# A change to a kernel

A Trainium2 kernel in raw Bass. Each change is traced through the code before it is run; then its result is given, and at the end why.

## The inputs

From the reference program:

~~~python
D_MODEL = 1024
BATCH = 1
SEQ = 256
DEPTH = 2
N_META = 16
Q_BLOCK = 128
GROUP_HEAD_DIM = 64
D_MIX = D_MODEL
ATTN_HEADS = 8
ATTN_HEAD_DIM = 64
D_ATTN = ATTN_HEADS * ATTN_HEAD_DIM
D_CONV = D_MIX // 4
D_SC = D_MIX - D_ATTN - D_CONV
CONV_KERNEL = 31
SC_KERNEL = 3
D_FF = 2816
FFN_KERNEL = 3
RMS_EPS = 1e-6
LN_EPS = 1e-5
IN_SPLITS = (D_ATTN, D_ATTN, D_ATTN, ATTN_HEADS,
             D_CONV, D_CONV,
             D_SC, D_SC, D_SC)
D_IN = sum(IN_SPLITS)
NEG_INF = -1e30
DEPTH_2 = 1
GRID_W = 64
CTX_LEN = 256
M_HEADS = 8
M_QK_DIM = 64
M_V_DIM = 128
M_QK = M_HEADS * M_QK_DIM
M_V = M_HEADS * M_V_DIM
M_CHUNK = 64
H_HEADS = 8
H_K_DIM = 128
H_V_DIM = 128
H_K = H_HEADS * H_K_DIM
H_V = H_HEADS * H_V_DIM
H_CHUNK = 16
FFN_HIDDEN = 2816
N_MOD = 9
EPS = 1e-6
PROJ_SIZES = (M_QK, M_QK, M_V, M_V, 2 * M_HEADS, 2 * M_HEADS,
              H_K, 2 * H_K, H_V, H_V, D_MODEL, D_MODEL)
_drawn_inputs = setup_inputs
def setup_inputs(seed=0):
    out = dict(first_inputs(seed))
    for name, value in second_inputs(seed + 1).items():
        if name != "x":
            out[name + "_2"] = value
    return out
def setup_inputs(seed=0):
    import zlib
    import numpy as np
    out = dict(_drawn_inputs(seed))
    spreads = {}
    factors = {'a_ln_b': 4.203,
     'ada_b_2': 4.217,
     'ffn1_norm_2': 5.877,
     'mix_norm_2': 4.338,
     'mlstm_norm_2': 61.347,
     'hgrn_lb_logits_2': 8.0,
     'hgrn_norm_2': 8.0,
     'ffn2_norm_2': 5.898}
    for name, (base, spread) in spreads.items():
        noise = np.random.default_rng([zlib.crc32(name.encode()), seed]).standard_normal(out[name].shape)
        drawn = base * np.exp(spread * noise) if base else spread * noise
        out[name] = jnp.asarray(drawn.astype(out[name].dtype))
    for name, factor in factors.items():
        out[name] = (out[name] * factor).astype(out[name].dtype)
    return out
~~~

## The kernel

This version passes the check below. Parts that the changes do not touch are left out, as marked.

~~~python
import itertools
from contextlib import ExitStack
import numpy as np
import concourse.bass as bass
from concourse import mybir
F32 = mybir.dt.float32
U8 = mybir.dt.uint8
ALU = mybir.AluOpType
ACT = mybir.ActivationFunctionType
AX_X = mybir.AxisListType.X
P = 128
D = 1024
KD = D // P
META = 16
SEQ = 256
T1 = META + SEQ
LAYERS = 2
# ... lines 18 to 21 left out
FF = 2816
KF = FF // P
SLOTS = 4
SK = KF // 2
# ... lines 26 to 32 left out
C_PRE, C_POST, C_HEAD, C_FPRE, C_FPOST, C_DWB, C_LNG, C_LNB, C_DW = 0, 8, 16, 24, 32, 40, 42, 44, 46
# ... lines 34 to 37 left out
NPAR = C_BF + 1
# ... lines 39 to 49 left out
        self.eng, self.places = eng, places
        self.count = {}
    def now(self, sem):
        return self.count.get(sem.name, 0)
    def skip(self, sem, n=1):
        self.count[sem.name] = self.count.get(sem.name, 0) + n
    def next(self, sem, n=1):
        self.skip(sem, n)
        return self.now(sem)
    def inc(self, sem, n=1):
        self.skip(sem, n)
        return n
# ... lines 62 to 66 left out
class Semaphores:
    def __init__(self, new):
        self.order_act = new("order_act")
        self.order_dve = new("order_dve")
        self.order_pool = new("order_pool")
# ... lines 72 to 116 left out
        self.ysq = new("ysq")
        self.h_new = new("h_new")
        self.tsum = new("tsum")
        self.wsum = new("wsum")
        self.prod = new("prod")
        self.snap = new("snap")
        self.cg_in = new("cg_in")
        self.cg_act = new("cg_act")
        self.first_sums = new("first_sums")
# ... lines 126 to 131 stand in the diff
        self.sg = new("sg")
        self.hid = new("hid")
# ... lines 134 to 136 left out
        self.sqc = new("sqc")
        self.cstat = new("cstat")
# ... lines 139 to 145 left out
        self.x2_ready = new("x2_ready")
# ... lines 147 to 186 left out
        self.at = new("at")
# ... lines 188 to 199 left out
        self.land = [new(f"land{r}") for r in range(SLOTS)]
        self.half = [new(f"half{r}") for r in range(SLOTS)]
        self.done = [new(f"done{r}") for r in range(SLOTS)]
        self.free = [new(f"free{b}") for b in range(8)]
def first_and_second_block(nc, a, out):
    places = {}
    ctx = ExitStack()
    with ctx:
        def sb(name, shape, dt=F32):
            return ctx.enter_context(nc.sbuf_tensor(name, shape, dt))
        S = Semaphores(lambda name: ctx.enter_context(nc.semaphore(name)))
        bank = [ctx.enter_context(nc.psum_tensor(f"bank{b}", [P, 512], F32)) for b in range(8)]
        W = [sb(f"W{r}", [P, SK, SW]) for r in range(SLOTS)]
# ... lines 213 to 223 left out
        H2 = sb("H2", [P, KD, 2 * SEQ])
        U = sb("U", [P, KD, 2 * SEQ])
        SQ = sb("SQ", [P, KD, 2 * SEQ])
        RS = sb("RS", [P, 2 * SEQ])
        LNT = sb("LNT", [P, 2 * SEQ])
        PLs = [sb(f"PL{l}", [P, NPAR]) for l in range(LAYERS)]
# ... lines 230 to 234 left out
        GATE = sb("GATE", [P, 3, KD, 2])
# ... lines 236 to 239 left out
        tri = sb("tri", [P, 2, P])
# ... lines 241 to 247 stand in the diff
                self.at = 0
            def __call__(self, *shape):
                n = int(np.prod(shape))
# ... lines 251 to 258 left out
        cut = Cut()
        XT = cut(5, D)
        CR = cut(P)
        cut = Cut()
        HID = cut(KF, T1)
        UU = HID[:, KF - KD:KF, :]
        Y = cut(KD, T1)
        Z = cut(2, 4, T1)
        CZ = cut(4, T1)
# ... lines 268 to 273 stand in the diff
        QA = cut(HEADS, T1)
# ... lines 275 to 290 left out
        cut.at = 0
        SP = [cut(384) for _ in range(3)]
# ... lines 293 to 296 left out
        cut.at = 0
# ... lines 298 to 300 left out
        cut = Cut()
        HID2 = cut(KF, 2 * SEQ)
# ... lines 303 to 308 stand in the diff
        HG = cut(HEADS, SEQ)
        MRG = cut(HEADS, SEQ)
        cut.at -= HEADS * SEQ
# ... lines 312 to 330 left out
        cut.at = HEADS * SEQ
# ... lines 332 to 352 left out
        cut.at = ARENA_WORDS - 4 * SW
# ... lines 354 to 356 left out
        SN = H1[:, :, :].rearrange("p a b -> p (a b)")[:, 0:8 * SEQ].rearrange("p (b i n) -> p b i n", b=2, i=4)
        WS = [SQ[:, 4 * b:4 * b + 4, :].rearrange("p i (k m) -> p i k m", k=4) for b in range(2)]
        CHAIN = ((0, 1, 7), (2, 3, 4))
        def token_halves(v):
            return v.rearrange("p k (c n j) -> p k n c j", c=2, n=2)
        def all_tokens(h, c):
            return token_halves(U[:, 4 * h:4 * h + 4, :])[:, :, c]
        def layer_tokens(h, c):
# ... lines 365 to 370 stand in the diff
        HHT = SQ[:, 4:8, :].rearrange("p a b -> p (a b)").rearrange("p (a b) -> p a b", a=KD)
# ... lines 372 to 392 left out
        def _(eng):
# ... lines 394 to 499 left out
            for g in range(2):
# ... lines 501 to 506 stand in the diff
            for i in range(PAIRS):
# ... lines 508 to 535 left out
        def _(eng):
# ... lines 537 to 543 left out
            mm = eng.matmul
            def take(b):
                eng.wait_ge(S.free[b], p.next(S.free[b]))
            eng.wait_ge(S.x_in, p.next(S.x_in, 128))
            widths = (P, P, META, P, P)
            for n, (t, half) in enumerate((t, half) for t in range(5) for half in range(2)):
                b, w = 4 + n % 4, widths[t]
                take(b)
                for k in range(4):
                    kk = 4 * half + k
# ... lines 554 to 565 left out
            def slot_fm(r, rhs, n, k=KD, tiles=2, m=P, wait_u=False, ready=S.u):
                eng.wait_ge(S.land[r], p.next(S.land[r], 16))
                for t in range(tiles):
                    b = 2 * (r % 2) + t
                    take(b)
                    for kk in range(k):
                        if wait_u and t == 0:
                            eng.wait_ge(ready, p.now(ready) - (KD - 1 - kk))
                        last = mm(bank[b][0:m, 0:n], W[r][:, kk, t * P:t * P + m], rhs(kk), start=kk == 0, stop=kk == k - 1)
                    sem = S.done[r] if t == tiles - 1 else S.half[r]
# ... lines 576 to 607 stand in the diff
# ... lines 608 to 614 left out
            def ada_columns(o, q):
                eng.wait_ge(S.ada_rows, p.next(S.ada_rows))
                for n in range(4):
                    last = mm(o[:, 2 * n:2 * n + 2], AR[:, q % 2, n * P:(n + 1) * P], SEL[:, :], start=True, stop=True,
                              skip_group_check=True)
                return last
            def mean_square(n, b=4, ready=S.sqa, full=S.stat, src=None):
                take(b)
                eng.wait_ge(ready, p.next(ready))
                mm(bank[b][:, 0:n], mean_d[:, :], SQ[:, 0, 0:n] if src is None else src, start=True, stop=True).then_inc(full, p.inc(full))
# ... lines 625 to 666 left out
            for l in range(LAYERS):
# ... lines 668 to 817 left out
                slot_fm(0, u1, T1, wait_u=True, ready=S.us)
# ... lines 819 to 848 stand in the diff
                return U[:, kk, :]
            def square_sum(n):
                stat(SQ, n, True, 1, ready=S.x2_ready)
# ... lines 852 to 878 left out
            def ffn(rhs, n, slot, extra=None):
                if not extra:
                    p.skip(S.u, KD)
                for g in range(11):
# ... lines 883 to 885 left out
                    elif g:
                        if g == 1:
# ... lines 888 to 896 stand in the diff
                    if extra:
# ... lines 898 to 919 stand in the diff
# ... lines 920 to 963 left out
            def align():
                eng.wait_ge(S.gf, p.next(S.gf))
                take(6)
                for d in range(2):
                    r = slice(64 + 32 * d, 64 + 32 * d + HEADS)
                    last = mm(bank[6][32 * d:32 * d + HEADS, :], ident[r, r], GF[r, :], start=True, stop=True,
                              skip_group_check=True)
# ... lines 971 to 1011 left out
                def sums(h):
                    eng.wait_ge(S.e_ready, p.next(S.e_ready))
                    if h == 0:
                        eng.wait_ge(S.c0, p.next(S.c0))
                    take(6)
                    take(7)
                    r0 = DH * h
                    for d in range(2):
                        for t in range(2):
                            blocks = [(0, 0), (2, 1)][t:t + 1]
                            if (d, t) == (0, 1):
                                blocks = [(1, 0)] + blocks
                            if (d, t) == (1, 0):
                                blocks = [(1, 1)] + blocks
                            last = group(bank[6 + d][:, t * VW:(t + 1) * VW],
                                         [(QW[r0:r0 + DH, d, t * P:(t + 1) * P], C0[r0:r0 + DH, d, :])] +
                                         [(EE[:, h, 3 * d + b, :], MV[:, s, h, :]) for b, s in blocks])
                    last.then_inc(S.num_full, p.inc(S.num_full))
# ... lines 1030 to 1122 left out
            def context(par):
                eng.wait_ge(S.qr, p.next(S.qr))
                eng.wait_ge(S.kc, p.next(S.kc, 2))
                for h in range(2):
                    take(6 + h)
                    for s_ in range(2):
                        last = group(bank[6 + h][:, s_ * SEQ:(s_ + 1) * SEQ],
                                     [(KK[par][:, 1, d, h, s_ * P:(s_ + 1) * P], QF[:, 1 - d, h, :]) for d in range(2)])
                last.then_inc(S.ct_full, p.inc(S.ct_full))
# ... lines 1132 to 1185 left out
        def _(eng):
            p = Count(eng, places)
            def fill(v, x):
                eng.memset(v, x).then_inc(S.order_pool, p.inc(S.order_pool))
                eng.wait_ge(S.order_pool, p.now(S.order_pool))
# ... lines 1191 to 1241 left out
            for l in range(LAYERS):
# ... lines 1243 to 1275 left out
                for n in range(18):
                    r = (2 + n) % 4
# ... lines 1278 to 1289 stand in the diff
                for n, src in enumerate((NGM[r, :], G4[r, 2, :])):
# ... lines 1291 to 1302 left out
        def _(eng):
# ... lines 1304 to 1335 left out
            def prepare(c):
                for k in range(KD):
                    if c != C_PRE or l:
# ... lines 1339 to 1355 stand in the diff
                r = (r + 1) % 4
                eng.wait_ge(S.done[r], p.next(S.done[r]))
                act(AR[:, q % 2, :], bank[b][:, :], ACT.Copy).then_inc(S.ada_rows, p.inc(S.ada_rows))
# ... lines 1359 to 1363 left out
            for l in range(LAYERS):
# ... lines 1365 to 1414 left out
                def mixed(pair):
                    eng.wait_ge(S.yt_full, p.next(S.yt_full))
                    act(YC[:, pair, :], bank[7][:, 0:T1], ACT.Copy).then_inc(S.order_act, p.inc(S.order_act))
                    eng.wait_ge(S.order_act, p.now(S.order_act))
                    eng.sem_inc(S.free[7], 1)
# ... lines 1420 to 1491 left out
                def up(g, r, first=False):
                    if first:
                        p.skip(S.z_used)
                    else:
                        eng.wait_ge(S.z_used, p.next(S.z_used))
                        for s in range(2):
                            for t in range(2):
                                tile(r + s, t, lambda b: act(Z[:, g, 2 * s + t, :], b[:, 0:T1], ACT.Copy), sem=S.z)
                    eng.wait_ge(S.cg, p.next(S.cg))
# ... lines 1501 to 1507 stand in the diff
                        for t in range(2):
                            c = C_FC + 2 * 2 * KF + s * KF + 2 * g + t
                            eng.wait_ge(S.zt, p.next(S.zt))
                            act(CZ[:, 2 * s + t, :], Z[:, g % 2, 2 * s + t, :], ACT.Copy, scale=PLs[l][:, c:c + 1]).then_inc(S.tap, p.inc(S.tap))
# ... lines 1512 to 1516 left out
                tables(LOG_EXP)
# ... lines 1518 to 1538 stand in the diff
                rstd(4, T1, RS[:, 0:T1], S.rs)
            for k in range(KD):
                eng.wait_ge(S.h_new, p.next(S.h_new))
                act(SQ[:, k, 0:SEQ], H2[:, k, 0:SEQ], ACT.Square).then_inc(S.sq, p.inc(S.sq))
# ... lines 1543 to 1567 left out
            def ffn(n, slot, i_norm, shift, extra=None):
# ... lines 1569 to 1577 left out
                tables(SILU)
# ... lines 1579 to 1585 stand in the diff
                        group(g, slot(g))
                    if extra:
# ... lines 1588 to 1597 stand in the diff
                eng.wait_ge(S.ada_full, p.next(S.ada_full))
# ... lines 1599 to 1771 left out
        def _(eng):
# ... lines 1773 to 1811 left out
            def add_up(m, ready, n=T1):
                eng.wait_ge(ready, p.next(ready))
                if m:
                    if m > 1:
                        eng.wait_ge(S.sqs, p.now(S.sqs))
                    sem = S.sqa if m == KD - 1 else S.sqs
                    tt(SQ[:, 0, 0:n], SQ[:, 0, 0:n], SQ[:, m, 0:n], ALU.add).then_inc(sem, p.inc(sem))
            def residual(last=False):
                n = SEQ if last else T1
                eng.wait_ge(S.rs, p.next(S.rs))
                for k in range(KD + 3):
# ... lines 1823 to 1826 left out
                    if 0 < k <= KD:
                        dst = H2[:, k - 1, 0:SEQ] if last else H1[:, k - 1, :]
# ... lines 1829 to 1860 left out
            def copy_parameters2(b):
# ... lines 1862 to 1876 left out
                tt(lv[:, 2], L[:, :, 0, :], lv[:, 0], ALU.subtract).then_inc(S.order_dve, p.inc(S.order_dve))
                eng.wait_ge(S.order_dve, p.now(S.order_dve))
                tt(lv[:, 3], L[:, :, 1, :], lv[:, 0], ALU.subtract).then_inc(S.order_dve, p.inc(S.order_dve))
                eng.wait_ge(S.order_dve, p.now(S.order_dve))
                ts(NB[:, :], P2[:, B_HF:B_HF + 16], -1.0, None, ALU.mult).then_inc(S.order_dve, p.inc(S.order_dve))
# ... lines 1882 to 1896 stand in the diff
                eng.reciprocal(LBC[:, 1, :], LBC[:, 1, :]).then_inc(S.order_dve, p.inc(S.order_dve))
                eng.wait_ge(S.order_dve, p.now(S.order_dve))
                tt(LBC[:, 0, :], LBC[:, 2, :], LBC[:, 1, :], ALU.mult).then_inc(S.order_dve, p.inc(S.order_dve))
                eng.wait_ge(S.order_dve, p.now(S.order_dve))
                ts(LBC[:, 1, :], LBC[:, 0, :], -1.0, 1.0, ALU.mult, ALU.add).then_inc(S.order_dve, p.inc(S.order_dve))
                eng.wait_ge(S.order_dve, p.now(S.order_dve))
                modulation(4, 0, 16, norm_at=(0,))
            def context_norm():
                eng.wait_ge(S.rsx, p.next(S.rsx))
                for k in range(KD):
                    stt(U[:, k, SEQ:2 * SEQ], H2[:, k, SEQ:2 * SEQ], GS[:, 0, k, 1:2], RSX, ALU.mult, ALU.mult).then_inc(S.un, p.inc(S.un))
# ... lines 1908 to 1914 left out
            def strip_half(r, t, h):
                return W[r][:, 4 * h:4 * h + 4, t * P:(t + 1) * P]
            def weight_sums(r, n):
# ... lines 1918 to 1924 left out
                tt(o[:, 3], strip_half(r, 0, 1), o[:, 1], ALU.subtract).then_inc(S.wsum, p.inc(S.wsum))
            def last_sums(r, n):
                o = WS[n % 2]
                eng.wait_ge(S.first_sums, p.next(S.first_sums))
# ... lines 1929 to 1945 stand in the diff
                if each:
                    each(0)
                eng.wait_ge(S.prod, p.next(S.prod))
                tt(dst(1).rearrange("p (a b) -> p a b", a=2), sn[:, 2:4, :],
                   bank[x][:, 0:w].unsqueeze(1).to_broadcast([P, 2, w]), ALU.add).then_inc(sem[1], p.inc(sem[1]))
                eng.wait_ge(sem[1], p.now(sem[1]))
                eng.sem_inc(S.free[x], 1)
                if each:
                    each(1)
            for l in range(LAYERS):
# ... lines 1956 to 2047 left out
                def up(g, n):
                    for i in range(4):
# ... lines 2050 to 2060 left out
                        stt(CZ[:, i, 2:], Z[:, g, i, 0:T1 - 2], w(0), CZ[:, i, 2:], ALU.mult, ALU.add).then_inc(sem, p.inc(sem))
                        eng.wait_ge(sem, p.now(sem))
                    eng.wait_ge(S.sg, p.next(S.sg))
                    tt(HID[:, bass.ds(n * 2, 2), :], SG[:, :, :], CZ[:, 2:4, :], ALU.mult).then_inc(S.hid, p.inc(S.hid))
                    eng.wait_ge(S.hid, p.now(S.hid))
# ... lines 2066 to 2072 stand in the diff
                                return par(C_FC + tap * 2 * KF + s * KF + 2 * g + t)
                            eng.wait_ge(S.tap, p.next(S.tap))
                            stt(CZ[:, i, 1:], Z[:, g % 2, i, 0:T1 - 1], w(1), CZ[:, i, 1:], ALU.mult, ALU.add).then_inc(S.order_dve, p.inc(S.order_dve))
                            eng.wait_ge(S.order_dve, p.now(S.order_dve))
                            sem = S.cg if i == 1 else S.order_dve
                            stt(CZ[:, i, 2:], Z[:, g % 2, i, 0:T1 - 2], w(0), CZ[:, i, 2:], ALU.mult, ALU.add).then_inc(sem, p.inc(sem))
# ... lines 2079 to 2087 left out
                token_sums(layer_tokens, [TBL[:, i] for i in range(4)])
                last_sums(2, 0)
                up(1, 1)
# ... lines 2091 to 2102 stand in the diff
                eng.wait_ge(S.free[b], p.now(S.free[b]))
# ... lines 2104 to 2126 left out
            def ffn(n, slot, i_norm, extra=None):
# ... lines 2128 to 2132 left out
                def group(g, r, m):
# ... lines 2134 to 2138 left out
                    for t in range(2):
# ... lines 2140 to 2142 left out
                        tt(HID2[:, m + t, 0:n], SG2[:, g % 2, t, 0:n], bank[b][:, 0:n], ALU.mult).then_inc(S.free[b], p.inc(S.free[b]))
                        eng.wait_ge(S.free[b], p.now(S.free[b]))
                    eng.sem_inc(S.hid, p.inc(S.hid))
                    eng.sem_inc(S.sg2, p.inc(S.sg2))
                def strassen_group(g):
# ... lines 2148 to 2154 stand in the diff
                        if t == 0:
                            eng.wait_ge(S.cg_act, p.next(S.cg_act))
                        sem = S.hid if t else S.order_dve
                        x, y, o = SG2[:, g % 2, t, 0:n], CU[:, t, 0:n], HID2[:, 2 * g + t, 0:n]
                        if extra:
                            x, y = (v.rearrange("p (n c j) -> p n c j", n=2, c=2) for v in (x, y))
# ... lines 2161 to 2167 stand in the diff
                    token_sums(all_tokens, [TB[:, i].rearrange("p k (c j) -> p k c j", c=2) for i in range(4)])
                else:
                    token_sums(latent_tokens, [TBF[:, i] for i in range(4)])
                for g in range(11):
# ... lines 2172 to 2178 left out
                    if extra:
                        p.skip(S.done[3])
                        p.skip(S.done[0])
# ... lines 2182 to 2201 stand in the diff
            norm(2 * SEQ, 1)
# ... lines 2203 to 2522 left out
~~~

## The check

Each version is built for the chip and then run in the instruction-level simulator with its race detector on. The run must end, and the outputs must be finite and agree with the reference within bounds. A version can fail by a data race, a semaphore race, a deadlock, NaN or inf, wrong values, a read of memory that it has not written, or a refusal by the build. The simulator fills memory that was never written with NaN and refuses most reads of bytes that still belong to an earlier tile.

## Change 1, to the kernel above

~~~diff
--- before.py
+++ after.py
@@ -126,6 +126,7 @@
         self.zt = new("zt")
         self.tap = new("tap")
         self.ws_free = new("ws_free")
+        self.part = new("part")
         self.z = new("z")
         self.z_used = new("z_used")
         self.cg = new("cg")
@@ -241,7 +242,7 @@
         lmask = sb("lmask", [P, 7, P], U8)
         HIB = sb("HIB", [P, D])
         SQC, SQX, RSX = HIB[:, 0:SEQ], HIB[:, SEQ:2 * SEQ], HIB[:, 2 * SEQ:3 * SEQ]
-        ARENA_WORDS = 20400
+        ARENA_WORDS = 20736
         arena = sb("arena", [P, ARENA_WORDS])
         class Cut:
             def __init__(self):
@@ -268,6 +269,10 @@
         SG = cut(2, T1)
         TMP = cut(T1)
         TBL = cut(4, 4, T1 // 2)
+        cut.at = KF * T1 + KD * T1
+        TDL = cut(3, SK, T1 // 2)
+        WDL = cut(4, SK, P)
+        CDL = cut(2, T1)
         SNL = cut(8, T1 // 2).rearrange("p (b i) n -> p b i n", b=2)
         cut.at = KF * T1 + KD * T1
         cut.at = KF * T1
@@ -303,6 +308,8 @@
         SG2 = cut(2, 2, 2 * SEQ)
         TB = cut(4, 4, SEQ)
         CU = cut(2, 2 * SEQ)
+        cut.at = KF * 2 * SEQ
+        TD = cut(3, SK, SEQ)
         BIASES = cut.at = ARENA_WORDS - 4 * SW - 2 * D - 512
         VB, OB, KB = cut(D), cut(D), cut(512)
         cut = Cut()
@@ -365,6 +372,17 @@
             return U[:, 4 * h:4 * h + 4, c * (T1 // 2):(c + 1) * (T1 // 2)]
         def latent_tokens(h, c):
             return U[:, 4 * h:4 * h + 4, c * P:(c + 1) * P]
+        def both_sequences(h, c):
+            return HID2[:, SK * h:SK * (h + 1), :].rearrange("p k (c n j) -> p k n c j", c=2, n=2)[:, :, c]
+        def latent_hidden(h, c):
+            return HID2[:, SK * h:SK * (h + 1), c * P:(c + 1) * P]
+        def layer_hidden(h, c):
+            return HID[:, SK * h:SK * (h + 1), c * (T1 // 2):(c + 1) * (T1 // 2)]
+        u_flat = U[:, :, :].rearrange("p a b -> p (a b)")
+        q_flat = SQ[:, 2:KD, :].rearrange("p a b -> p (a b)")
+        WD = [v[:, i * SK * P:(i + 1) * SK * P].rearrange("p (k m) -> p k m", k=SK) for v in (u_flat, q_flat) for i in range(2)]
+        CD = u_flat[:, 2 * SK * P:2 * SK * P + 4 * SEQ].rearrange("p (a b) -> p a b", a=2)
+        TDF = TD.rearrange("p i k n -> p (i k n)")[:, 0:3 * SK * P].rearrange("p (i k n) -> p i k n", i=3, k=SK)
         TBF = TB.rearrange("p i k n -> p (i k n)")[:, 0:16 * P].rearrange("p (i k n) -> p i k n", i=4, k=4)
         SNF = SN.rearrange("p b i n -> p (b i n)")[:, 0:8 * P].rearrange("p (b i n) -> p b i n", b=2, i=4)
         HMT = SQ[:, 0:4, :].rearrange("p a b -> p (a b)").rearrange("p (a b) -> p a b", a=KD)
@@ -501,6 +519,7 @@
                 for d in range(2):
                     eng.dma_start(W[3][:, 0:KD, 64 * g + 32 * d:64 * g + 32 * d + 8],
                                   strip(w_mix, M_IF + 16 * g + 8 * d, n=8)).then_inc(S.land[3], p.inc(S.land[3], 16))
+            eng.wait_ge(S.x2_ready, p.next(S.x2_ready))
             for dst, c, n in ((KB, M_K, 512), (VB, M_V, D), (OB, M_O, D)):
                 eng.dma_start(dst, a["mix_b_in_2"][0, c:c + n].partition_broadcast(P)).then_inc(S.mb, p.inc(S.mb, 16))
             eng.dma_start(HIB[:, :], a["mix_b_in_2"][0, R_I:R_I + D].partition_broadcast(P)).then_inc(S.hib, p.inc(S.hib, 16))
@@ -576,32 +595,58 @@
                     last.then_inc(sem, p.inc(sem))
             def u1(kk):
                 return U[:, kk, 0:T1]
-            def seven_products(r, n, w, tokens, sums):
-                x, y, z = CHAIN[r % 2]
-                raw = lambda t, h: lambda k: W[r][:, 4 * h + k, t * P:(t + 1) * P]
-                summed = lambda i: lambda k: WS[n % 2][:, i, k, :]
-                mixed = lambda i: lambda k: sums[:, i, k, :]
-                token = lambda h, c: lambda k: tokens(h, c)[:, k]
-                def product(o, left, right, fresh=True):
-                    for k in range(4):
-                        last = mm(o, left(k), right(k), start=fresh and k == 0, stop=k == 3, skip_group_check=True)
+            def seven_products(chain, kt, w, slots, left, right, sums, ready=(1, 0, 0), fresh_tokens=False, hidden=False):
+                x, y, z = CHAIN[chain]
+                def product(o, a, b, adds=False, release=()):
+                    for k in range(kt):
+                        last = mm(o, a(k), b[:, k], start=not adds and k == 0, stop=k == kt - 1, skip_group_check=True)
+                        if k < len(release):
+                            last.then_inc(S.done[release[k]], p.inc(S.done[release[k]]))
                     return last
-                eng.wait_ge(S.land[r], p.next(S.land[r], 16))
+                def summed_tokens():
+                    if fresh_tokens:
+                        eng.wait_ge(S.tsum, p.next(S.tsum))
+                def strip_half(t, h):
+                    if len(slots) == 2:
+                        return lambda k: W[slots[h]][:, k, t * P:(t + 1) * P]
+                    return lambda k: W[slots[0]][:, kt * h + k, t * P:(t + 1) * P]
+                def sums_of(i):
+                    return lambda k: left(i)[:, k]
+                eng.wait_ge(S.land[slots[0]], p.next(S.land[slots[0]], 16))
+                if hidden:
+                    eng.wait_ge(S.hid, p.now(S.hid) - 5)
                 take(x)
-                product(bank[x][:, 0:w], raw(0, 0), token(0, 0)).then_inc(S.prod, p.inc(S.prod))
+                product(bank[x][:, 0:w], strip_half(0, 0), right(0, 0)).then_inc(S.prod, p.inc(S.prod))
+                if len(slots) == 2:
+                    eng.wait_ge(S.land[slots[1]], p.next(S.land[slots[1]], 16))
+                if hidden:
+                    eng.wait_ge(S.hid, p.now(S.hid))
                 take(y)
-                product(bank[y][:, 0:w], raw(0, 1), token(1, 0))
+                product(bank[y][:, 0:w], strip_half(0, 1), right(1, 0))
                 take(z)
-                eng.wait_ge(S.wsum, p.next(S.wsum))
-                product(bank[z][:, 0:w], summed(0), mixed(0)).then_inc(S.prod, p.inc(S.prod))
+                eng.wait_ge(S.wsum, p.next(S.wsum, ready[0]))
+                summed_tokens()
+                product(bank[z][:, 0:w], sums_of(0), sums(0)).then_inc(S.prod, p.inc(S.prod))
+                if ready[1]:
+                    eng.wait_ge(S.wsum, p.next(S.wsum, ready[1]))
+                summed_tokens()
                 eng.wait_ge(S.snap, p.next(S.snap))
-                product(bank[x][:, 0:w], summed(1), mixed(1), False).then_inc(S.prod, p.inc(S.prod))
-                product(bank[y][:, w:2 * w], raw(1, 1), mixed(3)).then_inc(S.done[r], p.inc(S.done[r]))
+                product(bank[x][:, 0:w], sums_of(1), sums(1), True).then_inc(S.prod, p.inc(S.prod))
+                summed_tokens()
+                product(bank[y][:, w:2 * w], strip_half(1, 1), sums(3)).then_inc(S.prod, p.inc(S.prod))
+                if ready[2]:
+                    eng.wait_ge(S.wsum, p.next(S.wsum, ready[2]))
                 eng.wait_ge(S.snap, p.next(S.snap))
-                product(bank[z][:, 0:w], summed(3), token(1, 1), False).then_inc(S.prod, p.inc(S.prod))
+                product(bank[z][:, 0:w], sums_of(3), right(1, 1), True, slots).then_inc(S.prod, p.inc(S.prod))
+                summed_tokens()
                 eng.wait_ge(S.snap, p.next(S.snap))
-                product(bank[x][:, 0:w], summed(2), mixed(2), False).then_inc(S.prod, p.inc(S.prod))
+                product(bank[x][:, 0:w], sums_of(2), sums(2), True).then_inc(S.prod, p.inc(S.prod))
                 p.skip(S.snap)
+            def strip_products(r, n, w, tokens, sums):
+                seven_products(r % 2, 4, w, (r,), lambda i: WS[n % 2][:, i], tokens, lambda i: sums[:, i])
+            def down_products(n, w, slots, left, hidden, sums):
+                seven_products(n % 2, SK, w, slots, left, hidden,
+                               lambda i: hidden(0, 1) if i == 2 else sums[:, min(i, 2)], (1, 1, 2), n == 0, True)
             def ada_products(b, r):
                 take(b)
                 for half in range(2):
@@ -819,30 +864,13 @@
                 slot_fm(1, u1, T1)
                 eng.wait_ge(S.tsum, p.next(S.tsum))
                 for n in range(18):
-                    seven_products((2 + n) % 4, n, T1 // 2, layer_tokens, TBL)
+                    strip_products((2 + n) % 4, n, T1 // 2, layer_tokens, TBL)
                 p.skip(S.hid, 11)
-                def down(j, n):
-                    for half in range(2):
-                        r = 2 * j + half
-                        eng.wait_ge(S.land[r], p.next(S.land[r], 16))
-                        eng.wait_ge(S.hid, p.now(S.hid) - (1 - half))
-                        for t in range(2):
-                            b = 2 * j + t
-                            if half == 0:
-                                take(b)
-                            for kk in range(SK):
-                                last = mm(bank[b][:, 0:n], W[r][:, kk, t * P:(t + 1) * P], HID[:, half * SK + kk, 0:n],
-                                          start=half == 0 and kk == 0, stop=half == 1 and kk == SK - 1,
-                                          skip_group_check=True)
-                            if half == 1 and t == 0:
-                                last.then_inc(S.half[r], p.inc(S.half[r]))
-                        last.then_inc(S.done[r], p.inc(S.done[r]))
-                down(0, T1)
-                down(1, T1)
-                if l:
-                    mean_square(SEQ, 5, S.sqc, S.cstat, SQC)
-                down(0, T1)
-                down(1, T1)
+                for n in range(4):
+                    j = 2 * (n % 2)
+                    down_products(n, T1 // 2, (j, j + 1), lambda i: WDL[:, i], layer_hidden, TDL)
+                    if l and n == 1:
+                        mean_square(SEQ, 5, S.sqc, S.cstat, SQC)
                 mean_square(T1)
             p.leave("modulated")
             def u2(kk):
@@ -888,9 +916,9 @@
                             eng.wait_ge(S.tsum, p.next(S.tsum))
                         for i in range(2):
                             if extra:
-                                seven_products(r + i, 2 * g + i, SEQ, all_tokens, TB)
+                                strip_products(r + i, 2 * g + i, SEQ, all_tokens, TB)
                             else:
-                                seven_products(r + i, 2 * g + i, P, latent_tokens, TBF)
+                                strip_products(r + i, 2 * g + i, P, latent_tokens, TBF)
                     else:
                         slot_fm(r, rhs, n, wait_u=g == 0)
                         slot_fm((r + 1) % 4, rhs, n)
@@ -898,22 +926,11 @@
                         extra(g)
                 p.skip(S.hid, 11)
                 for u in range(4):
-                    for half in range(2):
-                        r = (slot(11 + u) + half) % 4
-                        eng.wait_ge(S.land[r], p.next(S.land[r], 16))
-                        eng.wait_ge(S.hid, p.now(S.hid) - (1 - half))
-                        for t in range(2):
-                            b = 2 * (u % 2) + t
-                            if half == 0:
-                                take(b)
-                            for kk in range(SK):
-                                last = mm(bank[b][:, 0:n], W[r][:, kk, t * P:(t + 1) * P],
-                                          HID2[:, half * SK + kk, 0:n],
-                                          start=half == 0 and kk == 0, stop=half == 1 and kk == SK - 1,
-                                          skip_group_check=True)
-                            if half == 1 and t == 0:
-                                last.then_inc(S.half[r], p.inc(S.half[r]))
-                        last.then_inc(S.done[r], p.inc(S.done[r]))
+                    r = slot(11 + u)
+                    if extra:
+                        down_products(u, SEQ, (r, (r + 1) % 4), lambda i: WD[i], both_sequences, TD)
+                    else:
+                        down_products(u, P, (r, (r + 1) % 4), lambda i: WD[i], latent_hidden, TDF)
                     if extra and u < 3:
                         extra(11 + u)
             def ada_turn(q):
@@ -1278,12 +1295,21 @@
                     part = lambda t, h: W[r][:, 4 * h:4 * h + 4, t * P:(t + 1) * P]
                     eng.wait_ge(S.land[r], p.next(S.land[r], 16))
                     if n > 1:
-                        eng.wait_ge(S.prod, p.next(S.prod, 5))
+                        eng.wait_ge(S.prod, p.next(S.prod, 6))
                     eng.tensor_tensor(WS[n % 2][:, 0], part(1, 0), part(1, 1), ALU.add).then_inc(S.order_pool, p.inc(S.order_pool))
                     eng.wait_ge(S.order_pool, p.now(S.order_pool))
                     eng.tensor_tensor(WS[n % 2][:, 2], part(0, 0), part(1, 0), ALU.subtract).then_inc(S.first_sums, p.inc(S.first_sums))
                     eng.wait_ge(S.first_sums, p.now(S.first_sums))
-                p.skip(S.prod, 10)
+                p.skip(S.prod, 12 + 24)
+                if l:
+                    fill(SQC, 0.0)
+                    for k in range(KD):
+                        x = H2[:, k, SEQ:2 * SEQ]
+                        eng.tensor_tensor(SQX, x, x, ALU.mult).then_inc(S.order_pool, p.inc(S.order_pool))
+                        eng.wait_ge(S.order_pool, p.now(S.order_pool))
+                        sem = S.sqc if k == KD - 1 else S.order_pool
+                        eng.tensor_tensor(SQC, SQC, SQX, ALU.add).then_inc(sem, p.inc(sem))
+                        eng.wait_ge(sem, p.now(sem))
             eng.wait_ge(S.gate_exp, p.next(S.gate_exp))
             for d in range(2):
                 r = slice(32 * d, 32 * d + HEADS)
@@ -1339,17 +1365,13 @@
                         eng.wait_ge(S.h_new, p.next(S.h_new))
                     act(UU[:, k, :], H1[:, k, :], ACT.Copy, scale=PLs[l][:, c + k:c + k + 1]).then_inc(S.u, p.inc(S.u))
                     act(SQ[:, k, 0:T1], H1[:, k, :], ACT.Square).then_inc(S.sq, p.inc(S.sq))
-            def snapshots(r, n, w, kept):
-                x, y, z = CHAIN[r % 2]
-                sn = kept[:, n % 2]
-                eng.wait_ge(S.prod, p.next(S.prod))
-                act(sn[:, 0, :], bank[x][:, 0:w], ACT.Copy).then_inc(S.snap, p.inc(S.snap))
-                eng.wait_ge(S.prod, p.next(S.prod))
-                act(sn[:, 3, :], bank[z][:, 0:w], ACT.Copy).then_inc(S.snap, p.inc(S.snap))
-                eng.wait_ge(S.prod, p.next(S.prod))
-                act(sn[:, 1, :], bank[x][:, 0:w], ACT.Copy).then_inc(S.snap, p.inc(S.snap))
-                eng.wait_ge(S.done[r], p.next(S.done[r]))
-                act(sn[:, 2, :], bank[y][:, w:2 * w], ACT.Copy).then_inc(S.snap, p.inc(S.snap))
+            def snapshots(chain, w, sn, slots):
+                x, y, z = CHAIN[chain]
+                for r in slots:
+                    p.skip(S.done[r])
+                for i, b, c in ((0, x, 0), (3, z, 0), (1, x, 0), (2, y, w)):
+                    eng.wait_ge(S.prod, p.next(S.prod))
+                    act(sn[:, i, :], bank[b][:, c:c + w], ACT.Copy).then_inc(S.snap, p.inc(S.snap))
                 p.skip(S.prod, 2)
             def ada_rows(b, r, q):
                 p.skip(S.done[r % 4])
@@ -1501,7 +1523,7 @@
                     act(SG[:, :, :], CZ[:, 0:2, :], ACT.Silu).then_inc(S.sg, p.inc(S.sg))
                 def up_products(g):
                     for s in range(2):
-                        snapshots((2 * g + 2) % 4 + s, 2 * (g - 2) + s, T1 // 2, SNL)
+                        snapshots(s, T1 // 2, SNL[:, s], ((2 * g + 2) % 4 + s,))
                         if s:
                             eng.wait_ge(S.cg, p.next(S.cg))
                             act(SG[:, :, :], CZ[:, 0:2, :], ACT.Silu).then_inc(S.sg, p.inc(S.sg))
@@ -1518,21 +1540,18 @@
                 if l:
                     eng.wait_ge(S.par2_ready, p.next(S.par2_ready))
                     act(LBC[:, 2:4, :], LBC[:, 2:4, :], ACT.Exp).then_inc(S.sig, p.inc(S.sig))
-                for i in range(2):
-                    for j in range(2):
-                        p.skip(S.done[2 * j])
-                        r = 2 * j + 1
-                        for t in range(2):
-                            sem = S.done[r] if t else S.half[r]
-                            eng.wait_ge(sem, p.next(sem))
-                            b = 2 * j + t
-                            m = i * 4 + 2 * j + t
-                            act(SQ[:, m, 0:T1], bank[b][:, 0:T1], ACT.Square).then_inc(S.ysq, p.inc(S.ysq))
-                            act(Y[:, m, :], bank[b][:, 0:T1], ACT.Copy, scale=PLs[l][:, C_FPOST + m:C_FPOST + m + 1]).then_inc(S.order_act, p.inc(S.order_act))
-                            eng.wait_ge(S.order_act, p.now(S.order_act))
-                            eng.sem_inc(S.free[b], 1)
-                    if l and i == 0:
+                for n in range(4):
+                    j = 2 * (n % 2)
+                    snapshots(n % 2, T1 // 2, SNL[:, n % 2], (j, j + 1))
+                    for t in range(2):
+                        m = 2 * n + t
+                        eng.wait_ge(S.part, p.next(S.part))
+                        act(SQ[:, m, 0:T1], CDL[:, t, :], ACT.Square).then_inc(S.ysq, p.inc(S.ysq))
+                        act(Y[:, m, :], CDL[:, t, :], ACT.Copy, scale=PLs[l][:, C_FPOST + m:C_FPOST + m + 1]).then_inc(S.order_act, p.inc(S.order_act))
+                        eng.wait_ge(S.order_act, p.now(S.order_act))
+                    if l and n == 1:
                         rstd(5, SEQ, RSX, S.rsx, full=S.cstat)
+                    if l and n == 2:
                         for k in range(KD):
                             eng.wait_ge(S.un, p.next(S.un))
                             act(U[:, k, SEQ:2 * SEQ], U[:, k, SEQ:2 * SEQ], ACT.Identity, bias=MOD[:, 0, k, 1:2]).then_inc(S.uc, p.inc(S.uc))
@@ -1579,7 +1598,7 @@
                 for g in range(11):
                     if g:
                         for i in range(2):
-                            snapshots(slot(g) + i, 2 * g + i, n // 2, SN if extra else SNF)
+                            snapshots((slot(g) + i) % 2, n // 2, (SN if extra else SNF)[:, i], (slot(g) + i,))
                         eng.wait_ge(S.cg_in, p.next(S.cg_in))
                         act(SG2[:, g % 2, :, 0:n], SG2[:, g % 2, :, 0:n], ACT.Silu).then_inc(S.cg_act, p.inc(S.cg_act))
                     else:
@@ -1588,10 +1607,7 @@
                         extra(g)
                 for u in range(4):
                     r = slot(11 + u)
-                    p.skip(S.done[r])
-                    r = (r + 1) % 4
-                    p.skip(S.half[r])
-                    p.skip(S.done[r])
+                    snapshots(u % 2, n // 2, (SN if extra else SNF)[:, u % 2], (r, (r + 1) % 4))
                     if extra and u < 3:
                         extra(11 + u)
             def ada_turn(q):
@@ -1882,15 +1898,6 @@
                 eng.wait_ge(S.order_dve, p.now(S.order_dve))
                 ts(MQB[:, :], P2[:, B_MQ:B_MQ + 4], DH ** -0.5, None, ALU.mult).then_inc(S.par2_ready, p.inc(S.par2_ready))
             def context():
-                eng.memset(SQC, 0.0).then_inc(S.order_dve, p.inc(S.order_dve))
-                eng.wait_ge(S.order_dve, p.now(S.order_dve))
-                for k in range(KD):
-                    x = H2[:, k, SEQ:2 * SEQ]
-                    tt(SQX, x, x, ALU.mult).then_inc(S.order_dve, p.inc(S.order_dve))
-                    eng.wait_ge(S.order_dve, p.now(S.order_dve))
-                    sem = S.sqc if k == KD - 1 else S.order_dve
-                    tt(SQC, SQC, SQX, ALU.add).then_inc(sem, p.inc(sem))
-                    eng.wait_ge(sem, p.now(sem))
                 eng.wait_ge(S.sig, p.next(S.sig))
                 tt(LBC[:, 1, :], LBC[:, 2, :], LBC[:, 3, :], ALU.add).then_inc(S.order_dve, p.inc(S.order_dve))
                 eng.wait_ge(S.order_dve, p.now(S.order_dve))
@@ -1929,17 +1936,41 @@
                 tt(o[:, 1], o[:, 0], strip_half(r, 0, 0), ALU.subtract).then_inc(S.order_dve, p.inc(S.order_dve))
                 eng.wait_ge(S.order_dve, p.now(S.order_dve))
                 tt(o[:, 3], strip_half(r, 0, 1), o[:, 1], ALU.subtract).then_inc(S.wsum, p.inc(S.wsum))
-            def assemble(r, n, w, kept, dst, sem, each=None):
-                x, y, z = CHAIN[r % 2]
-                sn = kept[:, n % 2]
-                p.skip(S.done[r])
+            def down_token_sums(hidden, o, i):
+                if i == 0:
+                    ins = tt(o[:, 0], hidden(0, 1), hidden(0, 0), ALU.subtract)
+                elif i == 1:
+                    ins = tt(o[:, 1], hidden(1, 1), o[:, 0], ALU.subtract)
+                elif i == 2:
+                    ins = tt(o[:, 2], hidden(1, 0), o[:, 1], ALU.subtract)
+                else:
+                    ins = tt(hidden(0, 1), hidden(1, 1), hidden(0, 1), ALU.subtract)
+                ins.then_inc(S.tsum, p.inc(S.tsum))
+                eng.wait_ge(S.tsum, p.now(S.tsum))
+            def down_sums(n, slots, o, hidden=None, sums=None):
+                a = lambda t, h: W[slots[h]][:, :, t * P:(t + 1) * P]
+                steps = ((0, a(1, 0), a(1, 1), ALU.add), (1, o(0), a(0, 0), ALU.subtract),
+                         (3, a(0, 1), o(1), ALU.subtract), (2, a(0, 0), a(1, 0), ALU.subtract))
+                for r in slots:
+                    eng.wait_ge(S.land[r], p.next(S.land[r], 16))
+                for i, (to, x, y, op) in enumerate(steps):
+                    if n == 0 and i < 3:
+                        down_token_sums(hidden, sums, i)
+                    tt(o(to), x, y, op).then_inc(S.wsum, p.inc(S.wsum))
+                    eng.wait_ge(S.wsum, p.now(S.wsum))
+                if n == 0:
+                    down_token_sums(hidden, sums, 3)
+            def assemble(chain, w, sn, dst, sem, slots, each=None):
+                x, y, z = CHAIN[chain]
+                for r in slots:
+                    p.skip(S.done[r])
                 for b in (x, y, z):
                     p.skip(S.free[b])
                 eng.wait_ge(S.snap, p.next(S.snap, 4))
                 tt(dst(0)[:, 0:w], sn[:, 0, :], bank[y][:, 0:w], ALU.add).then_inc(S.order_dve, p.inc(S.order_dve))
                 eng.wait_ge(S.order_dve, p.now(S.order_dve))
                 eng.sem_inc(S.free[y], 1)
-                eng.wait_ge(S.prod, p.next(S.prod, 4))
+                eng.wait_ge(S.prod, p.next(S.prod, 5))
                 tt(dst(0)[:, w:2 * w], sn[:, 1, :], bank[z][:, 0:w], ALU.add).then_inc(sem[0], p.inc(sem[0]))
                 eng.wait_ge(sem[0], p.now(sem[0]))
                 eng.sem_inc(S.free[z], 1)
@@ -2066,7 +2097,7 @@
                 def up_products(g):
                     for s in range(2):
                         n = 2 * (g - 2) + s
-                        assemble((2 + n) % 4, n, T1 // 2, SNL, lambda t: Z[:, g % 2, 2 * s + t, :], (S.zt, S.zt))
+                        assemble(s, T1 // 2, SNL[:, s], lambda t: Z[:, g % 2, 2 * s + t, :], (S.zt, S.zt), ((2 + n) % 4,))
                         for t in range(2):
                             i = 2 * s + t
                             def w(tap):
@@ -2091,12 +2122,21 @@
                 last_sums(3, 1)
                 for g in range(2, 11):
                     up_products(g)
-                if l:
-                    context()
-                for m in range(KD):
+                for r in range(SLOTS):
+                    p.skip(S.land[r], 16 * (6 if r > 1 else 5))
+                for n in range(4):
+                    j = 2 * (n % 2)
+                    down_sums(n, (j, j + 1), lambda i: WDL[:, i], layer_hidden, TDL)
+                    if l and n == 1:
+                        context()
+                    for m in range(2 * n - 2, 2 * n):
+                        if m >= 0:
+                            add_up(m, S.ysq)
+                    if l and n == 2:
+                        context_norm()
+                    assemble(n % 2, T1 // 2, SNL[:, n % 2], lambda t: CDL[:, t, :], (S.part, S.part), (j, j + 1))
+                for m in range(6, 8):
                     add_up(m, S.ysq)
-                    if l and m == 3:
-                        context_norm()
                 residual(l > 0)
             def free(b, ins):
                 ins.then_inc(S.free[b], p.inc(S.free[b]))
@@ -2148,7 +2188,7 @@
                     r = slot(g)
                     kept = SN if extra else SNF
                     weight_sums(r + 1, 2 * g + 1)
-                    assemble(r, 2 * g, n // 2, kept, lambda t: SG2[:, g % 2, t, 0:n], (S.order_dve, S.cg_in))
+                    assemble(r % 2, n // 2, kept[:, 0], lambda t: SG2[:, g % 2, t, 0:n], (S.order_dve, S.cg_in), (r,))
                     if g < 10:
                         weight_sums(slot(g + 1), 2 * g + 2)
                     def hidden(t):
@@ -2161,7 +2201,7 @@
                             o = o.rearrange("p (c n j) -> p n c j", c=2, n=2)
                         tt(o, x, y, ALU.mult).then_inc(sem, p.inc(sem))
                         eng.wait_ge(sem, p.now(sem))
-                    assemble(r + 1, 2 * g + 1, n // 2, kept, lambda t: CU[:, t, 0:n], (S.order_dve, S.order_dve), hidden)
+                    assemble((r + 1) % 2, n // 2, kept[:, 1], lambda t: CU[:, t, 0:n], (S.order_dve, S.order_dve), (r + 1,), hidden)
                 eng.wait_ge(S.u, p.now(S.u))
                 if extra:
                     eng.wait_ge(S.uc, p.next(S.uc, KD))
@@ -2182,20 +2222,26 @@
                 if extra:
                     extra()
                 no_squares(n)
+                kept = SN if extra else SNF
                 for u in range(4):
                     r = slot(11 + u)
-                    p.skip(S.done[r])
-                    r = (r + 1) % 4
-                    for t in range(2):
-                        b = 2 * (u % 2) + t
-                        sem = S.done[r] if t else S.half[r]
-                        eng.wait_ge(sem, p.next(sem))
+                    slots = (r, (r + 1) % 4)
+                    if extra:
+                        down_sums(u, slots, lambda i: WD[i], both_sequences, TD)
+                    else:
+                        down_sums(u, slots, lambda i: WD[i], latent_hidden, TDF)
+                    def update(t):
                         for c in range(n // SEQ):
                             x = H2[:, 2 * u + t, c * SEQ:(c + 1) * SEQ]
-                            ins = stt(x, bank[b][:, c * SEQ:(c + 1) * SEQ], GATE[:, i_norm, 2 * u + t, c:c + 1], x, ALU.mult, ALU.add)
-                        ins.then_inc(S.free[b], p.inc(S.free[b]))
-                        eng.wait_ge(S.free[b], p.now(S.free[b]))
+                            y = CD[:, t, 0:n]
+                            if extra:
+                                x = x.rearrange("p (n j) -> p n j", n=2)
+                                y = y.rearrange("p (n c j) -> p c n j", n=2, c=2)[:, c]
+                            ins = stt(x, y, GATE[:, i_norm, 2 * u + t, c:c + 1], x, ALU.mult, ALU.add)
+                        ins.then_inc(S.order_dve, p.inc(S.order_dve))
+                        eng.wait_ge(S.order_dve, p.now(S.order_dve))
                         add_square(H2[:, 2 * u + t, 0:n], n)
+                    assemble(u % 2, n // 2, kept[:, u % 2], lambda t: CD[:, t, 0:n], (S.order_dve, S.order_dve), slots, update)
                 eng.memset(tick[:, 0:1], 0.0).then_inc(S.x2_ready, p.inc(S.x2_ready))
                 eng.wait_ge(S.x2_ready, p.now(S.x2_ready))
             ffn(2 * SEQ, lambda g: 1, 0, lambda: modulation(8, 16, 48, norm_at=(1,), gate_at=(0, 1)))
~~~

### Trace

1. The hunks, in order.
 - New semaphore `part`.
 - `ARENA_WORDS` 20400 to 20736.
 - Arena views `TDL`, `WDL`, `CDL` for the layers (`SNL` moves behind them), and `TD` after `HID2`.
 - Hidden-half views. `WD` and `CD` lie over `U` and `SQ[:, 2:]`.
 - An `x2_ready` wait before the bias DMAs.
 - PE: `seven_products` is generalised, with six `prod` and `done` moved; both down projections use it.
 - Pool: counts 6 and 12 + 24; it takes over the context squares.
 - ACT: `snapshots` rewritten; layer squares and copies read `CDL`.
 - DVE: `down_token_sums`, `down_sums`, a new `assemble`, a `land` skip and a new final update.

2. Layer arena. `TDL` starts at 22*272 + 8*272 = 8160, with 3*11*136 = 4488 words to 12648. `WDL` adds 5632 to 18280, `CDL` 544 to 18824, `SNL` 1088 to 19912, below 20736. In the second block, `TD` runs from 11264 to 19712. `WD[0:2]` takes 2816 words of `U` and `CD` 1024 more, 3840 of 4096. `WD[2:4]` takes 2816 of 3072. Growth is 1344 bytes per partition. All views fit.

3. Algebra. The weights give S1=A21+A22, S2=S1-A11, S4=A12-S2, S3=A11-A21. The tokens give T1=B12-B11, T2=B22-T1, B21-T2, and in place B22-B12. Bank x holds P1, then +S2T2, then +S3T3. Bank z holds S1T1, then +S4B22. Bank y holds A12B21 and A22(B21-T2). `sn1 + z` is C12, and `sn[2:4] + x` is C21 and C22. `sums[:, min(i, 2)]` gives slice 2 for i=3, and i=2 picks `hidden(0, 1)`. The four quarters are right.

4. Does overwriting `hidden(0, 1)` hurt PE? PE reads only (0,0), (1,0) and (1,1) raw. T1 is formed earlier on DVE with a `tsum` wait behind it. PE consumes `tsum` 1, 2, 3, 4 before T1, T2, slice 2 and T3. Closed.

5. Weight sums. DVE increments `wsum` for o0, o1, o3, o2. PE takes 1, 1, 2: the first before S1, the second before S2, and both last before S4 and S3. `done` is raised by matmuls k=0 and k=1 of the S4 product, after every raw W read, and the Trainium skill ("TensorE: Matmul & The Clock Gate") says matmuls complete in program order. DVE's reads of W are finished by then too, since `wsum` was waited. The slots are free when announced.

6. Counts of `prod`. PE: P1, S1T1, S2T2, y second half, S4B22, S3T3 = 6. ACT waits 4 and skips 2. DVE waits 5 and then 1. Pool waits 6 for 16 strips and skips 12 for the last two, plus 24 for four down units. All agree per layer.

7. Banks. PE waits `snap` 1 before rewriting x, 2 before z, and 3 before the last x. DVE reads y after `snap` 4, which follows `prod` 4, PE's last write to y. It reads z after `prod` 5 and x after `prod` 6. The start on `bank[y][:, w:2 * w]` clears bits over the bank, but y's first half is complete and nothing adds to it; the Trainium skill ("PSUM — Partial Sum Buffer") says the clear leaves data. Each of x, y and z is taken once and freed once.

8. `land` on DVE. A layer has 22 up strips: slots 2,3 then 0,1, then 18 starting at 2. Slots 2 and 3 get 1 + 5 = 6, slots 0 and 1 get 1 + 4 = 5, matching `6 if r>1 else 5`. The base before them sits in omitted lines. Down adds two per slot. Where `extra` exists, `slot` returns 1, so the down pair is always 1,2 while the skipped `done[3]` and `done[0]` belong to the ada loads.

9. Hidden readiness. `now - 5` of 11 is six groups, tiles 0..11, and half 0 needs tiles 0..10. The full count precedes half 1. Closed.

10. Overlays. `TD` covers `SG2`, `TB` and `CU`. DVE writes it after group 10's second `assemble`, which waited the sixth `prod`; no PE read of `TB` or of the WS sums remains. `TDL` over `Z`, `CZ`, `SG` and `TBL` closes likewise. `TD` also crosses `BIASES` at 20736 - 1024 - 2048 - 512 = 17152. The first `x2_ready` comes after the first FFN's final update, and the added DMA wait holds those loads until then.

11. Can `CDL` be rewritten while ACT copies it? `ysq` is raised by Square, before Copy, so it does not cover Copy. However, `assemble(n + 1)` first waits four `snap`, and those ACT instructions follow `eng.wait_ge(S.order_act, p.now(S.order_act))` after the Copy. Closed. `CDL[:, 0]` is read after the first `part`, `CDL[:, 1]` after the second. Snapshot buffer n%2 is reused only after `take(x)`, freed once `sn` was read.

12. Cycles in layer 1. DVE runs `context()` at n=1, and its `sig` precedes ACT's loop. PE runs the context mean square after n=1 using Pool's `sqc`; ACT computes `RSX` before snapshots(2). DVE calls `context_norm` at n=2 before assembling 2, and ACT waits `un` only after n=2. No cycle. In the first FFN, DVE's modulation comes before any down sum. `modulation(8, 16, 48)` covers 32 tiles, which is eight turns of four, and ten turns run in the up groups. The omitted body could wait for more, but the printed sizes give no such need.

13. Squares. Pool now reads `H2` context columns. `fill` and each product and sum wait `order_pool`, and the last raises `sqc` once. The operands are SBUF, legal for GPSIMD. The original writer of `H2` is not printed; Pool has followed many `prod` values by then. `add_up` covers 0,1; 2,3; 4,5; then 6,7.

14. Shapes. With `extra`, `hidden` is [P, 11, 2, 128] while `TD[:, i]` is [P, 11, 256]. Element counts and order agree, (c, j) in both. The older code reshapes `TB` for the same case, so a builder that compares DVE shapes would refuse this. The Trainium skill does not say, and the helper `tt` is not printed. This stays the open risk, with no printed line that refuses it.

15. Final update. `CD` is ordered (n, c, j). `y` at fixed c is [P, n, j], and `x` is split the same way. For latents `CD[:, t, 0:n]` is 256 wide against `x` of 256. The `WD` reuse follows the sixth `prod`.

16. Weighing. The counts, banks, overlays and algebra close. The riskiest new access is the rewrite of `CDL`, closed by the `snap` wait behind ACT's `order_act` wait. The unmatched view shape in `down_token_sums` is the main doubt, then the omitted `land` base. The forecast is that the version passes.

Verdict before the run: it passes the check (chance of passing: 69 in 100).

### Result

The version passed the check. It also gave the right result on a Trainium2 chip.

## Why change 1 passed

A near version failed with a data race:

~~~text
RaceCondition: Single-core race (core 0)
READ(W0) without proper synchronization with prior op WRITE(W0) that updates land0 to 592, but this READ only waited on land0 >= 576. The prior op is SDMA packets on HWDGE queue of SP (qSPDynamicHW) engines 0,1,2,3,4,5,6,7,8,9,10,11,12,13,14,15 (#77 on engine 0).
Prior Instruction I-175 :  SP DMACopy wait:S[done0]>=13 out=[dt.float32@W0_set:[[2816, 128], [256, 11], [1, 256]]] in=[dt.float32@in_ffn_w_down_dram_set:[[1024, 128], [131072, 11], [1, 256]]] queue=qSPDynamicHW mode=Copy oob_is_err=True cce_op=AluOpType.bypass single_packet=False ant_dge_precooked=True  update:S[land0]+=16
[cut]
~~~

From that version to this one:

~~~diff
--- before.py
+++ after.py
@@ -2123,4 +2123,6 @@
                 for g in range(2, 11):
                     up_products(g)
+                for r in range(SLOTS):
+                    p.skip(S.land[r], 16 * (6 if r > 1 else 5))
                 for n in range(4):
                     j = 2 * (n % 2)
~~~

The easiest break was DVE's count on `land`. In the layers the last strips' landing is waited for by Pool, and DVE waits `first_sums`; `down_sums` is DVE's first printed own wait there, `eng.wait_ge(S.land[r], p.next(S.land[r], 16))`. For that wait to name the down load, the counter must first step past the up strips. `p.skip(S.land[r], 16 * (6 if r > 1 else 5))` does that for slots 1, 2 and 3: the 18 strips at `(2 + n) % 4` give slots 2 and 3 five each and slots 0 and 1 four each, plus one each from the first two groups.

The near version lacks exactly those two lines. Its first down waits, on slots 0 and 1, then both ask for less than needed and are met by old loads. The message reports a READ of W0 covered only up to `land0 >= 576`, while I-175, the `ffn_w_down` load into W0, raises it to 592. The difference of 16 is one load. The 576 is likely the last up strip's landing, known to DVE through Pool's `first_sums`; the message does not name the reader. The deciding rule, that a read of a slot needs proper synchronization with its own load, is in the message. The skill page on DMA also says that only the full increment means the data has landed.

The trace in hindsight. The forecast was right. Step 8 decided it: it recounted the strips per slot and matched `6 if r > 1 else 5`, the very lines the near version lacks. The result settles step 14's doubt (the build takes the unmatched view shapes). Steps 8, 12, 13 and 14 leaned in part on left-out lines: the base count of `land`, the omitted modulation body, the first writer of `H2`'s context columns, and the helper `tt`. Step 8 counted the skip but did not say that its absence would be a race on W.

To carry over. When an engine begins to wait itself on a slot's load semaphore that another engine waited on before, count every earlier load of each slot and check that its private counter is advanced by that amount before the first wait.
